# A change to a kernel

A Trainium2 kernel in raw Bass. Each change is traced through the code before it is run; then its result is given, and at the end why.

## The inputs

From the reference program:

~~~python
D_MODEL = 1024
BATCH = 1
SEQ = 1024
DEPTH = 1
CHUNK = 64
Q_BLOCK = 128
PLE_DIM = 256
D_FF = 4 * D_MODEL
EPS = 1e-6
GLA_HEADS = 4
GLA_DK = D_MODEL // 16
GLA_DV = D_MODEL // 8
GLA_GATE_RANK = 16
GLA_TAU = 16.0
GLA_WIDTH = GLA_HEADS * GLA_DV
MLA_HEADS = 8
MLA_NOPE = 64
MLA_ROPE = 32
MLA_V = 64
MLA_QK = MLA_NOPE + MLA_ROPE
MLA_Q_RANK = 256
MLA_KV_RANK = 128
MLA_WIDTH = MLA_HEADS * MLA_V
ROPE_THETA = 10000.0
D_MIX = GLA_WIDTH + MLA_WIDTH
IN_SPLITS = (GLA_HEADS * GLA_DK, GLA_HEADS * GLA_DK, GLA_WIDTH, GLA_GATE_RANK,
             GLA_WIDTH, MLA_Q_RANK, MLA_KV_RANK, MLA_ROPE)
D_IN = (GLA_HEADS * GLA_DK * 2 + GLA_WIDTH * 2 + GLA_GATE_RANK
        + MLA_Q_RANK + MLA_KV_RANK + MLA_ROPE)
POOL_WINDOWS = (2, 4, 8, 16)
N_POOL_GROUPS = len(POOL_WINDOWS)
POOL_WIDTH = D_MODEL // 2
POOL_GC = POOL_WIDTH // N_POOL_GROUPS
HEAD_DIM = 64
N_Q_HEADS = (D_MODEL // 2) // HEAD_DIM
N_KV_HEADS = 2
GROUP = N_Q_HEADS // N_KV_HEADS
WINDOW = 128
BLOCK = 128
def setup_inputs(seed=0):
    out = dict(first_inputs(seed))
    for name, value in second_inputs(seed + 1).items():
        if name != "x":
            out[name + "_2"] = value
    return out
def setup_inputs(seed=0):
    import zlib
    import numpy as np
    out = dict(_drawn_inputs(seed))
    spreads = {}
    factors = {'gla_gate_b': 2.89,
     'mla_q_norm': 6.879,
     'mla_kv_norm': 3.632,
     'qk_norm_q': 6.492,
     'qk_norm_k': 6.408,
     'ple_norm': 14.731,
     'b_ple_gate': 14.937,
     'b_in_2': 4.556,
     'attn_sinks_2': 8.0,
     'gla_gate_w2': 3.274,
     'gla_out_norm': 3.25}
    for name, (base, spread) in spreads.items():
        noise = np.random.default_rng([zlib.crc32(name.encode()), seed]).standard_normal(out[name].shape)
        drawn = base * np.exp(spread * noise) if base else spread * noise
        out[name] = __import__('jax').numpy.asarray(drawn.astype(out[name].dtype))
    for name, factor in factors.items():
        out[name] = (out[name] * factor).astype(out[name].dtype)
    return out
~~~

## The kernel

This version passes the check below. Parts that the changes do not touch are left out, as marked.

~~~python
import math
from contextlib import ExitStack
import concourse.bass as bass
import numpy as np
from concourse import mybir
F32 = mybir.dt.float32
F32R = mybir.dt.float32r
I32 = mybir.dt.int32
ACT = mybir.ActivationFunctionType
ALU = mybir.AluOpType
AX_X = mybir.AxisListType.X
P = 128
S = 1024
D = 1024
DT = D // P
HALF = 512
WIN = S // P
EPS = 1e-6
CHUNK = 64
GH, GDK, GDV, GRANK = 4, 64, 128, 16
# ... lines 21 to 26 stand in the diff
B_PP, B_WIN, B_WOUT, B_MLP1 = 0, 2, 18, 26
B_GATE, B_WIN2, B_MRG, B_WO2, B_MLP2, B_END = 90, 98, 108, 132, 140, 204
O_PP, O_WIN, O_WOUT, O_UP1, O_H1, O_GATE, O_WIN2, O_Y, O_WO2, O_UP2, O_H2 = (
    0, 2, 10, 18, 26, 58, 66, 74, 82, 90, 98)
C_ATTN, C_MLP, C_PLE, C_BPLE, C_MIXPRE, C_MIXPOST, C_MLPPRE, C_MLPPOST = range(0, 64, 8)
C_BIN, C_POOLS, C_GATEB, C_GOUT, C_QN, C_KVN, C_QKQ, C_QKK, C_SINK = 64, 90, 94, 96, 97, 99, 100, 101, 102
NCOL = 110
def build(nc, t):
    ctx = ExitStack()
    with ctx:
        base = (nc.sbuf_base + 31) // 32 * 32
        nc.bump_sbuf(int(207.75 * 1024) + base - nc.sbuf_base)
        def at(name, shape, kb, dt=F32):
            return nc.alloc_sbuf_tensor_at(name, shape, dt, offset=base + int(kb * 1024))
        def sem(name):
            return ctx.enter_context(nc.semaphore(name))
        XB, PB, QB_, WB, TB, RB, CB = 0, 32, 96, 160, 184, 192, 204
        X = at("X", [P, DT, S], XB)
        opP_hi, opP_lo = at("opP_hi", [P, DT, S], PB, F32R), at("opP_lo", [P, DT, S], PB + 32, F32R)
        opQ_hi, opQ_lo = at("opQ_hi", [P, DT, S], QB_, F32R), at("opQ_lo", [P, DT, S], QB_ + 32, F32R)
        w_stage = at("w_stage", [P, 2, 1024], WB)
        w_hi, w_lo = at("w_hi", [P, 2, 1024], WB + 8, F32R), at("w_lo", [P, 2, 1024], WB + 16, F32R)
        T = at("T", [P, 2, S], TB)
# ... lines 50 to 52 left out
        ones = at("ones", [P, P], CB)
        ident = at("ident", [P, P], CB + 0.5)
        col = at("col", [P, NCOL], CB + 1)
        small = at("small", [P, 64], CB + 1.5)
        eps_c, one_c, halfpi_c = small[:, 0:1], small[:, 1:2], small[:, 2:3]
# ... lines 58 to 60 left out
        Z = at("Z", [P, 16, S], QB_)
# ... lines 62 to 72 left out
        SC = at("SC", [P, 2, 2, WIN, P], XB + 16)
        reset = at("reset", [P, S], XB + 16)
# ... lines 75 to 98 stand in the diff
        swk = at("swk", [P, S], QB_ + 48)
        kpad = at("kpad", [P, P + S], QB_ + 52)
# ... lines 101 to 113 left out
        ps = ctx.enter_context(nc.psum_tensor("ps", [P, 8, HALF], F32))
        def banks(a, n):
            return ps[:, a:a + n, :].rearrange("p a b -> p (a b)")
        w_landed = [sem("w_landed0"), sem("w_landed1")]
        w_hi_done, w_lo_done = sem("w_hi_done"), sem("w_lo_done")
        mm_done, evac_done = sem("mm_done"), sem("evac_done")
# ... lines 120 to 126 stand in the diff
        relu_sq = sem("relu_sq")
        pp_back, gated, pp_used, x_upd = sem("pp_back"), sem("gated"), sem("pp_used"), sem("x_upd")
        y_stored = sem("y_stored")
        g = {n: sem("gla_" + n) for n in (
# ... lines 131 to 139 stand in the diff
        fin, x2_spilled = sem("fin"), sem("x2_spilled")
        def bc(ap, shape):
            return ap.to_broadcast(shape)
        class Link:
            def __init__(self, eng, steps):
                self.eng, self.steps, self.n = eng, steps, 0
            def __call__(self, ins):
# ... lines 147 to 152 stand in the diff
                    body(i * 2 + (b0 + j), i + b0 // 2, i * 2 + (n0 + j), j)
        block = ctx.enter_context(nc.Block())
        @block.sync
        def _(sp):
            def load(b, turn, n, slot):
                if not (isinstance(b, int) and b < 2):
                    sp.wait_ge(w_lo_done, b - 1)
                sp.dma_start(w_stage[:, slot, :], t["w_stream"][bass.ds(b * P, P), :]).then_inc(w_landed[slot], 16)
            load(0, 0, 0, 0)
            load(1, 0, 1, 1)
            stream(sp, 2, B_WOUT, load)
# ... lines 164 to 170 stand in the diff
                sp.wait_ge(m["nrm"], h * 2 + 2)
                if not isinstance(h, int) or h >= 1:
                    sp.wait_ge(m["rope"], h)
                sp.dma_start(SW[64:80, :, :], QK[80:96, slot, :, :]).then_inc(m["swap"], 16)
                sp.dma_start(SW[80:96, :, :], QK[64:80, slot, :, :]).then_inc(m["swap"], 16)
# ... lines 176 to 178 left out
            with sp.Fori(0, MH // 2 - 1) as i:
                head_weights(i * 2 + 2, 0)
                swap(i * 2 + 1, 1)
# ... lines 182 to 191 stand in the diff
            pool.dma_start(col[:, :], t["cols"]).then_inc(cst_landed, 16)
            pool.dma_start(ident[:, :], t["ident"]).then_inc(cst_landed, 16)
            pool.dma_start(p_f[:, :, :], t["pT"].rearrange("(k p) n -> p k n", p=P)).then_inc(p_landed, 16)
            for k in range(DT):
                pool.dma_start(X[:, k, :], t["xT"][k * P:(k + 1) * P, :]).then_inc(x_landed[k], 16)
# ... lines 197 to 210 left out
            pool.wait_ge(g["fin"], GH)
            pool.dma_start(wv_m[:, :], t["w_uv"]).then_inc(m["misc"], 16)
# ... lines 213 to 218 stand in the diff
            with pool.Fori(1, DT) as i:
                pool.wait_ge(pp_used, i)
                pool.wait_ge(pp_spilled, 16)
                pool.dma_start(T[:, 1, :], t["pp_spill"][bass.ds(i * P, P), :]).then_inc(pp_back, 16)
            pool.wait_ge(x_upd, DT)
# ... lines 224 to 259 left out
        def _(act):
# ... lines 261 to 272 left out
            def square(src, norm, n, waited=False):
                if not waited:
                    square_free(norm, n)
# ... lines 276 to 283 stand in the diff
            def inverse_root(norm, users_done):
# ... lines 285 to 287 left out
                act.activation(R[:, :], R[:, :], ACT.Exp, scale=-0.5).then_inc(r_done, 1)
# ... lines 289 to 322 left out
            for h in range(GH):
# ... lines 324 to 327 left out
                act.wait_ge(g["nst"], h + 1)
                root = head_root[h]
                link(act.activation(root, banks(2 * h, 2), ACT.Ln, scale=1.0 / GDV, bias=eps_c))
                act.activation(root, root, ACT.Exp, scale=-0.5).then_inc(g["rn"], 1)
# ... lines 332 to 337 stand in the diff
            for a, width in ((0, 256), (1, 128)):
# ... lines 339 to 404 stand in the diff
                act.wait_ge(evac_done, b + 1)
# ... lines 406 to 507 left out
            with act.Fori(0, 4) as i:
                for j in range(2):
                    for q in range(3):
                        o = 3 * j + q
                        next_high(i * 6 + (B_MRG + o), i * 3 + (B_MRG + o) // 2, o % 2)
                        if q < 2:
                            act.wait_ge(evac_done, i * 6 + (B_MRG + o + 1))
                            settle()
                            act.activation(T[:, q, :], T[:, q, :], ACT.Sigmoid,
                                           bias=one(col, i * 2 + (C_BIN + 10 + 8 * q + j))).then_inc(s["sig"], 1)
# ... lines 518 to 547 left out
        def _(v):
            link = Link(v, dve_step)
            def w_low(b, turn, slot):
                v.wait_ge(w_hi_done, b + 1)
                v.tensor_tensor(w_lo[:, slot, :], w_stage[:, slot, :], w_hi[:, slot, :].bitcast(F32), ALU.subtract)\
# ... lines 553 to 560 stand in the diff
                v.wait_ge(operand_hi, n + (count + 1))
                h = tile(hi, n).bitcast(F32)
                if cbase is None:
                    ins = v.tensor_tensor(tile(lo, n), src, h, ALU.subtract)
                else:
                    ins = v.scalar_tensor_tensor(tile(lo, n), src, one(col, n + cbase), h, ALU.mult, ALU.subtract)
                ins.then_inc(operand_ready, 1)
# ... lines 568 to 664 left out
            for h in range(GH):
                o, gr = Z[:, 4 + h, :], Z[:, 12 + h, :]
                v.wait_ge(g["rn"], h + 1)
                link(v.scalar_tensor_tensor(o, o, col[:, C_GOUT:C_GOUT + 1], head_root[h], ALU.mult, ALU.mult))
                v.wait_ge(g["sig"], h + 1)
# ... lines 670 to 675 stand in the diff
                v.wait_ge(m["r"], a + 1)
# ... lines 677 to 680 left out
                v.sem_inc(m["lat"], 1)
            v.wait_ge(m["misc"], 64)
            v.wait_ge(m["stat"], 2)
            rows = slice(64, 96)
# ... lines 685 to 694 left out
            pi32 = float(np.nextafter(np.float32(math.pi), np.float32(0)))
            v.tensor_scalar(ang[rows, :], ang[rows, :], pi32, -pi32, ALU.min, ALU.max).then_inc(m["angle"], 1)
# ... lines 697 to 772 stand in the diff
                add_square(1, n)
# ... lines 774 to 869 left out
                    v.tensor_tensor(z, z, sw, ALU.add).then_inc(s["rope"], 1)
                else:
                    v.wait_ge(s["zero"], 1)
                    v.tensor_tensor(kpad[:, P:P + S], Z2[:, 8, :], swk[:, :], ALU.add).then_inc(s["rope"], 1)
# ... lines 874 to 884 left out
                v.tensor_reduce(m8, S2[:, :, :], AX_X, ALU.max).then_inc(s["sc"], 1)
                v.wait_ge(s["sc"], n * 5 + 2)
                v.tensor_tensor(m8, m8, sink, ALU.max).then_inc(s["sc"], 1)
                v.wait_ge(s["sc"], n * 5 + 3)
                v.tensor_scalar(nm8, m8, -1.0, None, ALU.mult).then_inc(s["sc"], 1)
                v.wait_ge(s["sc"], n * 5 + 4)
                v.tensor_tensor(m8, sink, m8, ALU.subtract).then_inc(s["mx"], 1)
                v.wait_ge(s["exp"], n * 9 + 9)
                v.tensor_tensor(r8, d8, e8, ALU.add).then_inc(s["sc"], 1)
# ... lines 894 to 963 left out
            for k in range(DT):
                link(v.scalar_tensor_tensor(X[:, k, :], X[:, k, :], col[:, C_MLPPOST + k:C_MLPPOST + k + 1], R[:, :],
                                            ALU.mult, ALU.mult))
                v.wait_ge(x_landed[k], 48)
# ... lines 968 to 979 stand in the diff
                                           start=(x == 0 and weight is wh and operand is hi),
                                           stop=(x == len(ks) - 1 and weight is wl))
# ... lines 982 to 992 stand in the diff
                if norm:
# ... lines 994 to 1072 left out
            for h in range(GH):
                pr, r = h // 2, slice(64 * (h % 2), 64 * (h % 2) + 64)
                for w in range(WIN):
                    dst = banks(2 * h, 2)[:, w * P:(w + 1) * P]
# ... lines 1077 to 1090 left out
            for a, src in ((0, SQ[:, 0, :]), (1, SW[:, 0, :])):
                pe.wait_ge(m["sq"], 3)
                for half in range(2):
                    mm = pe.matmul(ps[:, 2 * a + half, :], ones[:, :], src[:, half * HALF:(half + 1) * HALF], start=True, stop=True)
# ... lines 1095 to 1186 stand in the diff
                    for off, hi, lo, ready in ((0, ahi, alo, lambda k: a0 + k + 1),
                                               (8, hhi, hlo, lambda k: gi * 8 + (h0 + k + 1))):
# ... lines 1189 to 1283 left out
    q, k, v, low, r, cq, ckv, kr = np.split(w_in, np.cumsum([256, 256, 512, 16, 512, 256, 128]), axis=1)
    z = np.zeros((D, 48), np.float32)
    misc = np.concatenate([low, z, kr, z[:, :32]], axis=1)
# ... lines 1287 to 1302 left out
    stream = np.concatenate(
        pp + [blocks(np.concatenate([cq, ckv, misc, q, k, v, r], axis=1)), blocks(w_out)]
        + mlp(f["w_mlp_up"][0], f["w_mlp_down"][0]) + [blocks(f["w_ple_gate"][0])]
        + [blocks(np.concatenate([w2[:, :512], q2, w2[:, 1024:1280]], axis=1))] + merge
        + [blocks(f["w_out_2"][0])] + mlp(f["w_up_2"][0], f["w_down_2"][0]), axis=0)
# ... lines 1308 to 1314 left out
    cols = np.concatenate(
        [vec(f[n][0]) for n in ("attn_norm", "mlp_norm", "ple_norm", "b_ple_gate")]
        + [vec(f[n][0]) for n in ("g_mix_pre_2", "g_mix_post_2", "g_mlp_pre_2", "g_mlp_post_2")]
        + [vec(np.concatenate([b2[:512], bq, b2[1024:]])), vec(f["pool_scale_2"][0]), vec(f["gla_gate_b"][0]),
           vec(f["gla_out_norm"][0]), vec(f["mla_q_norm"][0]), vec(f["mla_kv_norm"][0]),
           vec(f["qk_norm_q"][0]), vec(f["qk_norm_k"][0]), np.broadcast_to(f["attn_sinks_2"][0][None], (P, 8))], axis=1)
# ... lines 1321 to 1326 left out
    inv = (10000.0 ** (-np.arange(0, 32, 2, dtype=np.float32) / np.float32(32))).astype(np.float32)
# ... lines 1328 to 1361 left out
~~~

## The check

Each version is built for the chip and then run in the instruction-level simulator with its race detector on. The run must end, and the outputs must be finite and agree with the reference within bounds. A version can fail by a data race, a semaphore race, a deadlock, NaN or inf, wrong values, a read of memory that it has not written, or a refusal by the build. The simulator fills memory that was never written with NaN and refuses most reads of bytes that still belong to an earlier tile.

## Change 1, to the kernel above

~~~diff
--- before.py
+++ after.py
@@ -21,6 +21,9 @@
 NCH = S // CHUNK
 MH, NOPE, ROPE, QKD = 8, 64, 32, 96
 LEVELS = [32, 16, 8, 4, 2, 1]
+PIECES = [(qt, c0, min((qt + 1) * P - c0, HALF)) for qt in range(WIN) for c0 in range(0, (qt + 1) * P, HALF)]
+PIECES_T = [(half, kt, max(half * HALF, kt * P), (half + 1) * HALF - max(half * HALF, kt * P))
+            for half in range(2) for kt in range(4 * half + 4)]
 HD, NQ, NKV = 64, 8, 2
 POOL_W = (2, 4, 8, 16)
 NEG = -1e30
@@ -75,24 +78,23 @@
         decay = small[:, 8:40]
         head_root = [KE[:, 0, :], KE[:, 1, :], E[:, 0, :], E[:, 1, :]]
         head_gate = [Bc[:, 0, :], Bc[:, 1, :], QX[:, 0, :], QX[:, 1, :]]
-        QK = at("QK", [P, 2, 2, S], PB)
-        SQ = at("SQ", [P, 2, S], PB + 16)
-        SW = at("SW", [P, 2, S], PB + 24)
-        RR = at("RR", [P, 2, S], PB + 32)
-        CT, SN = at("CT", [P, S], PB + 40), at("SN", [P, S], PB + 44)
-        PR = at("PR", [P, 2, S], PB + 48)
-        PT = at("PT", [P, 2, S], PB + 56)
-        VM = at("VM", [P, WIN, 512], XB)
-        OT = at("OT", [P, WIN, 512], XB + 16)
+        QK = at("QK", [P, 2, 2, S], XB)
+        SQ = at("SQ", [P, 2, S], XB + 16)
+        SW = at("SW", [P, 2, S], XB + 24)
+        RR = at("RR", [P, 2, S], PB)
+        CT, SN = at("CT", [P, S], PB + 8), at("SN", [P, S], PB + 12)
+        PT = at("PT", [P, 4, HALF], PB + 32)
+        VA = at("VA", [P, 2, WIN, P], PB + 40)
         wq_h = at("wq_h", [P, 2, 192], QB_ + 16)
         wk_h = at("wk_h", [P, 2, 64], QB_ + 17.5)
         wv_m = at("wv_m", [P, 512], QB_ + 18)
         freq = at("freq", [P, 1], QB_ + 20)
         sgn = at("sgn", [P, 1], QB_ + 20.03125)
+        mrow = at("mrow", [P, P], QB_ + 20.5)
         pos_i = at("pos_i", [P, S], QB_ + 24, I32)
-        ang, kf, ki = at("ang", [P, S], PB + 16), at("kf", [P, S], PB + 20), at("ki", [P, S], PB + 24, I32)
-        nmx = small[:, 40:44]
-        den = small[:, 44:48]
+        ang, kf, ki = at("ang", [P, S], XB + 16), at("kf", [P, S], XB + 20), at("ki", [P, S], XB + 24, I32)
+        mx8 = small[:, 40:48]
+        mxb = small[:, 48:52]
         Z2 = at("Z2", [P, 10, S], QB_)
         tabC, tabS = at("tabC", [P, S], QB_ + 40), at("tabS", [P, S], QB_ + 44)
         swq = at("swq", [P, 4, S], QB_)
@@ -120,7 +122,7 @@
         operand_hi, operand_ready = sem("operand_hi"), sem("operand_ready")
         sq_done, ssq_done, stat_done, r_done = sem("sq_done"), sem("ssq_done"), sem("stat_done"), sem("r_done")
         x_landed = [sem(f"x_landed{k}") for k in range(DT)]
-        x_back = [sem(f"x_back{k}") for k in range(DT)]
+        x_back = [sem("x_back0"), sem("x_back1")]
         p_landed, cst_landed, ones_set = sem("p_landed"), sem("cst_landed"), sem("ones_set")
         pp_mm, pp_evac, pp_spilled = sem("pp_mm"), sem("pp_evac"), sem("pp_spilled")
         act_step, dve_step, pool_step = sem("act_step"), sem("dve_step"), sem("pool_step")
@@ -131,9 +133,8 @@
             "consts", "logit", "lin", "soft", "cum", "exps", "kdec", "tr", "trc", "upd", "states",
             "lexp", "lq", "lk", "lmm", "lcp", "out", "oraw", "sq", "nst", "rn", "sig", "fin")}
         m = {n: sem("mla_" + n) for n in (
-            "w0", "w1", "misc", "stat", "r", "lat", "vmm", "vev", "tab", "proj", "pev", "krot", "sq", "nst",
-            "rr", "nrm", "swap", "rope", "qk", "mx", "exp", "tr", "trc", "pv", "ofree", "otr", "otc",
-            "done", "sfree", "inv", "pfree", "prepfree", "angle", "sin")}
+            "w0", "w1", "misc", "consts", "stat", "r", "lat", "tab", "angle", "sin", "job", "jev", "sq", "rr", "nrm",
+            "swap", "swn", "rope", "scores", "corner", "red", "mx", "st", "exp", "pv", "inv", "ofree", "krot")}
         s = {n: sem("swa_" + n) for n in (
             "consts", "z", "pool", "ptmp", "pmm", "y", "vtr", "vtc", "zero", "swap", "rope", "blk", "qk", "sc", "mx",
             "exp", "den", "tra", "tca", "trb", "tcb", "pv", "on", "otr", "otc", "spill", "sig", "mrg", "mt")}
@@ -147,6 +148,8 @@
                 ins.then_inc(self.steps, 1)
                 self.n += 1
                 self.eng.wait_ge(self.steps, self.n)
+        def tile(ap, n):
+            return ap[:, n, :] if isinstance(n, int) else ap[:, bass.ds(n, 1), :].rearrange("p a b -> p (a b)")
         def stream(eng, b0, n, body, n0=0):
             with eng.Fori(0, n // 2) as i:
                 for j in range(2):
@@ -164,7 +167,7 @@
             sp.wait_ge(g["fin"], GH)
             def head_weights(h, slot):
                 if not isinstance(h, int) or h >= 2:
-                    sp.wait_ge(m["proj"], h * 4 - 4)
+                    sp.wait_ge(m["job"], h * 12 - 20)
                 sp.dma_start(wq_h[:, slot, :], t["w_uq"][bass.ds(h * P, P), :]).then_inc(m[f"w{slot}"], 16)
                 sp.dma_start(wk_h[:, slot, :], t["w_uk"][bass.ds(h * P, P), :]).then_inc(m[f"w{slot}"], 16)
             def swap(h, slot):
@@ -182,10 +185,18 @@
                 head_weights(i * 2 + 3, 1)
                 swap(i * 2 + 2, 0)
             swap(MH - 1, 1)
-            sp.wait_ge(m["done"], 4)
-            for k in range(DT):
-                sp.dma_start(X[:, k, :], t["xT"][k * P:(k + 1) * P, :]).then_inc(x_back[k], 16)
-            stream(sp, B_WOUT + 2, B_END - B_WOUT - 2, load)
+            sp.wait_ge(m["st"], 12 * MH + 1)
+            def residual(k, turn, slot):
+                if not isinstance(k, int):
+                    sp.wait_ge(x_back[slot], turn * 16)
+                sp.dma_start(tile(X, k), t["xT"][bass.ds(k * P, P), :]).then_inc(x_back[slot], 16)
+            residual(0, 0, 0)
+            residual(1, 0, 1)
+            with sp.Fori(0, 3) as i:
+                for j in range(2):
+                    load(i * 2 + (B_WOUT + 2 + j), None, None, j)
+                    residual(i * 2 + (2 + j), i + 1, j)
+            stream(sp, B_WOUT + 8, B_END - B_WOUT - 8, load)
         @block.gpsimd
         def _(pool):
             link = Link(pool, pool_step)
@@ -213,6 +224,20 @@
             pool.dma_start(freq[64:96, :], t["freq"]).then_inc(m["misc"], 16)
             pool.dma_start(sgn[64:96, :], t["sgn"]).then_inc(m["misc"], 16)
             pool.dma_start(pos_i[64:96, :], t["positions"].partition_broadcast(ROPE)).then_inc(m["misc"], 16)
+            pool.memset(QK[96:97, :, 1, :], -1.0).then_inc(m["consts"], 1)
+            pool.wait_ge(m["consts"], 1)
+            pool.memset(VA[:, 0, :, 64:128], 1.0).then_inc(m["consts"], 1)
+            pool.wait_ge(m["consts"], 2)
+            pool.memset(VA[:, 1, :, 0:64], 1.0).then_inc(m["consts"], 1)
+            pool.wait_ge(m["consts"], 3)
+            pool.memset(mrow[0:1, 0:64], 0.0).then_inc(m["consts"], 1)
+            pool.wait_ge(m["consts"], 4)
+            pool.memset(mrow[0:1, 64:128], NEG).then_inc(m["consts"], 1)
+            pool.wait_ge(m["tab"], 2)
+            with pool.Fori(0, MH) as h:
+                pool.wait_ge(m["swap"], h * 32 + 32)
+                pool.tensor_tensor(SW[64:96, :, :], SW[64:96, :, :], bc(SN[64:96, :].unsqueeze(1), [ROPE, 2, S]), ALU.mult)\
+                    .then_inc(m["swn"], 1)
             pool.wait_ge(pp_spilled, 16)
             pool.wait_ge(operand_ready, O_H1 + 32)
             pool.dma_start(T[:, 1, :], t["pp_spill"][0:P, :]).then_inc(pp_back, 16)
@@ -276,8 +301,6 @@
                 act.activation(sqs[:, :], src, ACT.Square).then_inc(sq_done, 1)
             def one(ap, n):
                 return ap[:, n:n + 1] if isinstance(n, int) else ap[:, bass.ds(n, 1)]
-            def tile(ap, n):
-                return ap[:, n, :] if isinstance(n, int) else ap[:, bass.ds(n, 1), :].rearrange("p a b -> p (a b)")
             def high(hi, src, cbase, n):
                 settle()
                 act.activation(tile(hi, n), src, ACT.Copy, scale=one(col, n + cbase)).then_inc(operand_hi, 1)
@@ -332,6 +355,8 @@
             for h in range(GH):
                 act.activation(head_gate[h], Z[:, 12 + h, :], ACT.Sigmoid).then_inc(g["sig"], 1)
             act.wait_ge(g["fin"], GH)
+            for k in range(4):
+                act.activation(opP_hi[:, 4 + k, :], Z[:, 12 + k, :], ACT.Copy).then_inc(operand_hi, 1)
             act.activation(SQ[:, 0, :], Z[:, 0, :], ACT.Square).then_inc(m["sq"], 1)
             act.activation(SQ[:, 1, :], Z[:, 1, :], ACT.Square).then_inc(m["sq"], 1)
             act.activation(SW[:, 0, :], Z[:, 2, :], ACT.Square).then_inc(m["sq"], 1)
@@ -339,66 +364,62 @@
                 act.wait_ge(m["stat"], a + 1)
                 link(act.activation(RR[:, a, :], banks(2 * a, 2), ACT.Ln, scale=1.0 / width, bias=eps_c))
                 act.activation(RR[:, a, :], RR[:, a, :], ACT.Exp, scale=-0.5).then_inc(m["r"], 1)
-            for w in range(WIN):
-                act.wait_ge(m["vmm"], w + 1)
-                act.activation(VM[:, w, :], ps[:, 4 + w % 2, :], ACT.Copy).then_inc(m["vev"], 1)
             act.wait_ge(m["angle"], 1)
             act.activation(SN[64:96, :], ang[64:96, :], ACT.Sin).then_inc(m["sin"], 1)
             link(act.activation(CT[64:96, :], ang[64:96, :], ACT.Abs))
             act.activation(CT[64:96, :], CT[64:96, :], ACT.Sin, scale=-1.0, bias=halfpi_c[64:96, :]).then_inc(m["sin"], 1)
-            def prep(h, slot, part):
-                if part < 4:
-                    a, hf = part // 2, part % 2
-                    rows = QKD if a == 0 else NOPE
-                    act.wait_ge(m["proj"], h * 4 + part + 1)
-                    if part == 0:
-                        act.wait_ge(m["prepfree"], h + 1)
-                    act.activation(QK[0:rows, slot, a, hf * HALF:(hf + 1) * HALF], ps[0:rows, 7, :], ACT.Copy)\
-                       .then_inc(m["pev"], 1)
-                    if part == 3:
+            def evacuate(h, slot, j):
+                bank, half = 6 + j % 2, slice(j % 2 * HALF, (j % 2 + 1) * HALF)
+                act.wait_ge(m["job"], h * 12 + (j + 1))
+                if j < 4:
+                    rows = QKD if j < 2 else NOPE
+                    act.activation(QK[0:rows, slot, j // 2, half], ps[0:rows, bank, :], ACT.Copy).then_inc(m["jev"], 1)
+                    if j == 3:
                         act.activation(QK[64:96, slot, 1, :], Z[64:96, 3, :], ACT.Copy).then_inc(m["krot"], 1)
-                        act.wait_ge(m["pev"], h * 8 + 4)
                         act.wait_ge(m["krot"], h + 1)
-                        act.activation(SQ[0:QKD, :, :], QK[0:QKD, slot, :, :], ACT.Square).then_inc(m["sq"], 1)
+                    if j % 2 == 1:
+                        act.wait_ge(m["jev"], h * 12 + (j + 1))
+                        act.activation(SQ[0:QKD, j // 2, :], QK[0:QKD, slot, j // 2, :], ACT.Square).then_inc(m["sq"], 1)
+                elif j < 6:
+                    act.activation(VA[:, slot, 4 * (j - 4):4 * (j - 3), 64 * slot:64 * slot + 64],
+                                   ps[:, bank, 0:256].rearrange("p (a b) -> p a b", a=4), ACT.Copy).then_inc(m["jev"], 1)
                 else:
-                    a, hf = part // 2 - 2, part % 2
-                    dst = RR[0:QKD, a, hf * HALF:(hf + 1) * HALF]
-                    act.wait_ge(m["nst"], h * 4 + part - 3)
-                    if part == 4 and (not isinstance(h, int) or h):
-                        act.wait_ge(m["nrm"], h * 2)
-                    act.activation(dst, ps[0:QKD, 7, :], ACT.Ln, scale=1.0 / QKD, bias=eps_c[0:QKD, :])\
-                       .then_inc(m["pev"], 1)
-                    act.wait_ge(m["pev"], h * 8 + part + 1)
-                    act.activation(dst, dst, ACT.Exp, scale=-0.5).then_inc(m["rr"], 1)
-            def soft(u, qt, slot):
-                width = (qt + 1) * P
-                act.wait_ge(m["mx"], u + 1)
-                act.wait_ge(m["pfree"], u + 1)
-                act.activation(PR[:, slot, 0:width], banks(2 * slot, 2)[:, 0:width], ACT.Exp, scale=1.0 / math.sqrt(QKD),
-                               bias=nmx[:, slot:slot + 1], accum_out=den[:, slot:slot + 1]).then_inc(m["exp"], 1)
+                    a = (j - 6) // 2
+                    act.activation(RR[0:QKD, a, half], ps[0:QKD, bank, :], ACT.Ln, scale=1.0 / QKD, bias=eps_c[0:QKD, :])\
+                       .then_inc(m["jev"], 1)
+                    if j == 9:
+                        act.wait_ge(m["jev"], h * 12 + 10)
+                        act.activation(RR[0:QKD, :, :], RR[0:QKD, :, :], ACT.Exp, scale=-0.5).then_inc(m["rr"], 1)
+            def rows_in(h, slot, more, r):
+                act.wait_ge(m["job"], h * 12 + (12 + (10 if more else 0) + r + 1))
+                act.activation(QK[96:97, slot, 0, r * HALF:(r + 1) * HALF], ps[0:1, 6 + r, :], ACT.Copy).then_inc(m["jev"], 1)
+            def head(h, slot, more):
+                if more:
+                    for j in range(10):
+                        evacuate(h + 1, 1 - slot, j)
+                for r in range(2):
+                    rows_in(h, slot, more, r)
+                for u, (half, kt, q0, width) in enumerate(PIECES_T):
+                    act.wait_ge(m["st"], h * 12 + (u + 2))
+                    act.wait_ge(m["pv"], h * 12 + (u + 1))
+                    act.activation(PT[:, u % 4, 0:width], ps[:, 2 + u % 2, 0:width], ACT.Exp, scale=1.0 / math.sqrt(QKD))\
+                       .then_inc(m["exp"], 1)
             act.wait_ge(m["tab"], 2)
-            act.sem_inc(m["pfree"], 2)
-            act.sem_inc(m["prepfree"], 2)
+            act.wait_ge(m["consts"], 5)
             act.sem_inc(m["exp"], 2)
             act.wait_ge(m["lat"], 3)
-            for part in range(8):
-                prep(0, 0, part)
-            def head_pair(i, last):
-                for j in range(2):
-                    h = i * 2 + j
-                    for qt in range(8):
-                        soft(h * 8 + qt, qt, qt % 2)
-                        if not (last and j == 1):
-                            prep(h + 1, 1 - j, qt)
-            with act.Fori(0, MH // 2 - 1) as i:
-                head_pair(i, False)
-            head_pair(MH // 2 - 1, True)
-            for f in range(4):
-                act.wait_ge(m["otr"], f + 1)
-                act.activation(Z[:, 8 + f, :], banks(2 * (f % 2), 2), ACT.Copy).then_inc(m["otc"], 1)
-            act.wait_ge(m["done"], 4)
-            for k in range(DT):
-                act.wait_ge(m["otc"], min(k + 1, 4))
+            for j in range(10):
+                evacuate(0, 0, j)
+            act.wait_ge(m["jev"], 10)
+            act.sem_inc(m["jev"], 2)
+            head(0, 0, True)
+            with act.Fori(0, 3) as i:
+                head(i * 2 + 1, 1, True)
+                head(i * 2 + 2, 0, True)
+            head(7, 1, False)
+            act.wait_ge(m["rope"], MH)
+            for k in range(4):
+                act.wait_ge(m["ofree"], 4 * k + 6)
                 act.activation(opP_hi[:, k, :], Z[:, 8 + k, :], ACT.Copy).then_inc(operand_hi, 1)
             def wout_step(b, turn, n, slot):
                 next_high(b, turn, slot)
@@ -553,8 +574,6 @@
                  .then_inc(w_lo_done, 1)
             def next_low(b, turn, slot):
                 w_low(b + 1, turn, 1 - slot)
-            def tile(ap, n):
-                return ap[:, n, :] if isinstance(n, int) else ap[:, bass.ds(n, 1), :].rearrange("p a b -> p (a b)")
             def one(ap, n):
                 return ap[:, n:n + 1] if isinstance(n, int) else ap[:, bass.ds(n, 1)]
             def low(hi, lo, src, count, n, cbase=None):
@@ -670,6 +689,10 @@
                 link(v.tensor_tensor(gr, gr, head_gate[h], ALU.mult))
                 v.tensor_tensor(gr, gr, o, ALU.mult).then_inc(g["fin"], 1)
             v.wait_ge(g["fin"], GH)
+            for k in range(4):
+                v.wait_ge(operand_hi, O_WOUT + k + 1)
+                v.tensor_tensor(opP_lo[:, 4 + k, :], Z[:, 12 + k, :], opP_hi[:, 4 + k, :].bitcast(F32), ALU.subtract)\
+                 .then_inc(operand_ready, 1)
             v.wait_ge(m["sq"], 2)
             v.tensor_tensor(SQ[:, 0, :], SQ[:, 0, :], SQ[:, 1, :], ALU.add).then_inc(m["lat"], 1)
             for a, tiles in ((0, (0, 1)), (1, (2,))):
@@ -697,76 +720,73 @@
             v.wait_ge(m["sin"], 2)
             v.tensor_scalar(SN[rows, :], SN[rows, :], sgn[rows, :], None, ALU.mult).then_inc(m["tab"], 1)
             v.sem_inc(m["tab"], 1)
-            def prep(h, slot, part):
-                if part == 5 or part == 7:
-                    a = part // 2 - 2
-                    v.wait_ge(m["rr"], h * 4 + part - 3)
+            def normalise(h, slot):
+                v.wait_ge(m["rr"], h + 1)
+                for a in range(2):
                     qk = QK[0:QKD, slot, a, :]
                     gain = col[0:QKD, C_QKQ + a:C_QKQ + a + 1]
                     v.scalar_tensor_tensor(qk, qk, gain, RR[0:QKD, a, :], ALU.mult, ALU.mult).then_inc(m["nrm"], 1)
-                if part == 7:
-                    v.wait_ge(m["nrm"], h * 2 + 2)
-                    v.wait_ge(m["swap"], h * 32 + 32)
-                    qk = QK[rows, slot, :, :]
-                    v.tensor_tensor(SW[rows, :, :], SW[rows, :, :], bc(SN[rows, :].unsqueeze(1), [ROPE, 2, S]), ALU.mult)\
-                     .then_inc(m["angle"], 1)
-                    v.tensor_tensor(qk, qk, bc(CT[rows, :].unsqueeze(1), [ROPE, 2, S]), ALU.mult).then_inc(m["angle"], 1)
-                    v.wait_ge(m["angle"], h * 2 + 3)
-                    v.tensor_tensor(qk, qk, SW[rows, :, :], ALU.add).then_inc(m["rope"], 1)
-            def unit_a(h, qt, slot):
-                u, width = h * 8 + qt, (qt + 1) * P
-                sc = banks(2 * slot, 2)
-                v.wait_ge(m["qk"], u + 1)
-                v.memset(sc[0:64, width - 64:width], NEG).then_inc(m["sfree"], 1)
-                v.wait_ge(m["sfree"], u * 3 + 1)
-                v.tensor_reduce(nmx[:, 2 + slot:3 + slot], sc[:, 0:width], AX_X, ALU.max).then_inc(m["sfree"], 1)
-                v.wait_ge(m["sfree"], u * 3 + 2)
-                v.tensor_scalar(nmx[:, slot:slot + 1], nmx[:, 2 + slot:3 + slot], -1.0 / math.sqrt(QKD), None, ALU.mult)\
-                 .then_inc(m["mx"], 1)
-                v.sem_inc(m["sfree"], 1)
-            def unit_b(h, qt, slot):
-                u, width = h * 8 + qt, (qt + 1) * P
-                nb = (width + HALF - 1) // HALF
-                for q in range(nb):
-                    cnt = sum((x + 4) // 4 for x in range(qt)) + q
-                    v.wait_ge(m["tr"], h * 12 + cnt + 1)
-                    w = min(HALF, width - q * HALF)
-                    v.tensor_copy(PT[:, slot, q * HALF:q * HALF + w], ps[:, 4 + q, 0:w]).then_inc(m["trc"], 1)
-                v.wait_ge(m["exp"], u + 3)
-                v.reciprocal(den[:, 2 + slot:3 + slot], den[:, slot:slot + 1]).then_inc(m["inv"], 1)
-            def unit_c(h, qt, slot):
-                u = h * 8 + qt
-                v.wait_ge(m["pv"], u + 1)
-                v.wait_ge(m["inv"], u + 1)
-                v.tensor_scalar(OT[:, qt, bass.ds(h * 64, 64)], ps[:, 6, qt * 64:(qt + 1) * 64], den[:, 2 + slot:3 + slot],
-                                None, ALU.mult).then_inc(m["ofree"], 1)
-            v.sem_inc(m["trc"], 1)
-            v.sem_inc(m["ofree"], 1)
+            def rotate(h, slot):
+                qk = QK[rows, slot, :, :]
+                v.wait_ge(m["nrm"], h * 2 + 2)
+                v.wait_ge(m["swap"], h * 32 + 32)
+                v.tensor_tensor(qk, qk, bc(CT[rows, :].unsqueeze(1), [ROPE, 2, S]), ALU.mult).then_inc(m["angle"], 1)
+                v.wait_ge(m["angle"], h + 2)
+                v.wait_ge(m["swn"], h + 1)
+                v.tensor_tensor(qk, qk, SW[rows, :, :], ALU.add).then_inc(m["rope"], 1)
+            def maximum(h, u):
+                qt, c0, width = PIECES[u]
+                sc = ps[:, u % 2, 0:width]
+                v.wait_ge(m["scores"], h * 12 + (u + 1))
+                if c0 + width == (qt + 1) * P:
+                    v.memset(sc[0:64, width - 64:width], NEG).then_inc(m["corner"], 1)
+                    v.wait_ge(m["corner"], h * 8 + (qt + 1))
+                dst = mx8[:, qt:qt + 1] if c0 == 0 else mxb[:, qt - 4:qt - 3]
+                v.tensor_reduce(dst, sc, AX_X, ALU.max).then_inc(m["red"], 1)
+            def output(h, n, slot, half):
+                o, sums = slice(64 * slot, 64 * slot + 64), slice(64 - 64 * slot, 128 - 64 * slot)
+                v.wait_ge(m["pv"], h * 12 + (8 if half == 0 else 16))
+                v.wait_ge(m["ofree"], h * 2 + (2 + half))
+                v.reciprocal(T[o, half, 0:HALF], ps[sums, 4 + half, :]).then_inc(m["inv"], 1)
+                v.wait_ge(m["inv"], h * 2 + (1 + half))
+                dst = Z[o, 8 + n, half * HALF:(half + 1) * HALF] if isinstance(n, int) else \
+                    Z[o, bass.ds(n + 8, 1), half * HALF:(half + 1) * HALF].rearrange("p a b -> p (a b)")
+                v.tensor_tensor(dst, ps[o, 4 + half, :], T[o, half, 0:HALF], ALU.mult).then_inc(m["ofree"], 1)
+            def head(h, n, n_before, slot, first, more):
+                for u in range(12):
+                    maximum(h, u)
+                    if u == 3:
+                        v.wait_ge(m["red"], h * 12 + 6)
+                        v.sem_inc(m["mx"], 1)
+                    if u == 5 and not first:
+                        output(h - 1, n_before, 1 - slot, 1)
+                v.wait_ge(m["red"], h * 12 + 14)
+                v.tensor_tensor(mx8[:, 4:8], mx8[:, 4:8], mxb, ALU.max).then_inc(m["mx"], 1)
+                if more:
+                    normalise(h + 1, 1 - slot)
+                output(h, n, slot, 0)
+                if more:
+                    rotate(h + 1, 1 - slot)
+            v.sem_inc(m["red"], 2)
+            v.sem_inc(m["ofree"], 2)
             v.wait_ge(m["lat"], 3)
-            for part in range(8):
-                prep(0, 0, part)
-            def head_pair(i, last):
-                for j in range(2):
-                    h = i * 2 + j
-                    for qt in range(8):
-                        unit_a(h, qt, qt % 2)
-                        unit_b(h, qt, qt % 2)
-                        unit_c(h, qt, qt % 2)
-                        if not (last and j == 1):
-                            prep(h + 1, 1 - j, qt)
-            with v.Fori(0, MH // 2 - 1) as i:
-                head_pair(i, False)
-            head_pair(MH // 2 - 1, True)
-            v.wait_ge(m["otr"], 4)
-            v.sem_inc(m["done"], 4)
-            for k in range(DT):
-                low(opP_hi, opP_lo, Z[:, 8 + k, :], O_WOUT - 0, k)
+            normalise(0, 0)
+            rotate(0, 0)
+            head(0, 0, None, 0, True, True)
+            with v.Fori(0, 3) as i:
+                head(i * 2 + 1, i, i, 1, False, True)
+                head(i * 2 + 2, i + 1, i, 0, False, True)
+            head(7, 3, 3, 1, False, False)
+            output(7, 3, 1, 1)
+            for k in range(4):
+                v.wait_ge(operand_hi, O_WOUT + 5 + k)
+                v.tensor_tensor(opP_lo[:, k, :], Z[:, 8 + k, :], opP_hi[:, k, :].bitcast(F32), ALU.subtract)\
+                 .then_inc(operand_ready, 1)
             zero_squares(1)
-            for k in range(DT):
-                v.wait_ge(x_back[k], 16)
             def wout_step(b, turn, n, slot):
                 next_low(b, turn, slot)
                 v.wait_ge(mm_done, b + 1)
+                v.wait_ge(x_back[slot], turn * 16 - (B_WOUT * 8 - 16))
                 v.tensor_tensor(tile(X, n), tile(X, n), banks(2 * slot, 2), ALU.add).then_inc(evac_done, 1)
                 v.wait_ge(evac_done, b + 1)
                 low(opQ_hi, opQ_lo, tile(X, n), O_UP1, n, C_MLP)
@@ -968,12 +988,12 @@
                 v.tensor_tensor(X[:, k, :], X[:, k, :], Xre[:, k, :], ALU.add).then_inc(fin, 1)
         @block.tensor
         def _(pe):
-            def product(psum, wslot, wcols, hi, lo, ks, ready=None):
+            def product(psum, wslot, wcols, hi, lo, ks, ready=None, by_tile=False):
                 for x, k in enumerate(ks):
                     if ready is not None:
                         pe.wait_ge(operand_ready, ready(k))
-                    wh = w_hi[:, wslot, wcols(x)]
-                    wl = w_lo[:, wslot, wcols(x)]
+                    wh = w_hi[:, wslot, wcols(k if by_tile else x)]
+                    wl = w_lo[:, wslot, wcols(k if by_tile else x)]
                     for weight, operand in ((wh, hi), (wh, lo), (wl, hi)):
                         for half in range(2):
                             mm = pe.matmul(ps[:, psum + half, :], weight, operand[:, k, half * HALF:(half + 1) * HALF],
@@ -982,11 +1002,11 @@
                 return mm
             def wcols(x):
                 return slice(x * P, (x + 1) * P)
-            def dense(hi, lo, ready):
+            def dense(hi, lo, ready, ks=range(DT)):
                 def body(b, turn, n, slot):
                     pe.wait_ge(w_lo_done, b + 1)
                     pe.wait_ge(evac_done, b - 1)
-                    product(2 * slot, slot, wcols, hi, lo, range(DT), ready).then_inc(mm_done, 1)
+                    product(2 * slot, slot, wcols, hi, lo, ks, ready, True).then_inc(mm_done, 1)
                 return body
             def statistic(norm):
                 pe.wait_ge(ssq_done, 9 * norm + 9)
@@ -1095,92 +1115,94 @@
                 mm.then_inc(m["stat"], 1)
             pe.wait_ge(m["lat"], 3)
             pe.wait_ge(m["misc"], 64)
-            for w in range(WIN):
-                if w >= 2:
-                    pe.wait_ge(m["vev"], w - 1)
-                pe.matmul(ps[:, 4 + w % 2, :], Z[:, 2, w * P:(w + 1) * P], wv_m[:, :], start=True, stop=True).then_inc(m["vmm"], 1)
-            def prep(h, slot, part):
-                if isinstance(h, int) and h == 0 and part == 0:
-                    pass
+            pe.wait_ge(m["consts"], 5)
+            pe.wait_ge(m["r"], 2)
+            def job(g):
+                if not isinstance(g, int) or g >= 2:
+                    pe.wait_ge(m["jev"], g - 1)
+            def make(h, slot, j):
+                bank, cols = 6 + j % 2, slice(j % 2 * HALF, (j % 2 + 1) * HALF)
+                job(h * 12 + j)
+                if j == 0:
+                    pe.wait_ge(m[f"w{slot}"], (h - slot) * 16 + 32)
+                    if not isinstance(h, int) or h >= 1:
+                        pe.wait_ge(m["st"], h * 12 - 11)
+                        pe.wait_ge(m["pv"], h * 12 - 8)
+                if j < 2:
+                    for k in range(2):
+                        mm = pe.matmul(ps[0:QKD, bank, :], wq_h[:, slot, k * QKD:(k + 1) * QKD], Z[:, k, cols],
+                                       start=(k == 0), stop=(k == 1))
+                elif j < 4:
+                    mm = pe.matmul(ps[0:NOPE, bank, :], wk_h[:, slot, :], Z[:, 2, cols], start=True, stop=True)
+                elif j < 6:
+                    for x in range(4):
+                        w = 4 * (j - 4) + x
+                        mm = pe.matmul(ps[:, bank, x * 64:(x + 1) * 64], Z[:, 2, w * P:(w + 1) * P],
+                                       wv_m[:, bass.ds(h * 64, 64)], start=True, stop=True)
                 else:
-                    pe.wait_ge(m["pev"], h * 8 + part)
-                if part < 4:
-                    a, hf = part // 2, part % 2
-                    cols = slice(hf * HALF, (hf + 1) * HALF)
-                    if part == 0:
-                        pe.wait_ge(m[f"w{slot}"], (h - slot) * 16 + 32)
-                    if a == 0:
-                        for k in range(2):
-                            mm = pe.matmul(ps[0:QKD, 7, :], wq_h[:, slot, k * QKD:(k + 1) * QKD], Z[:, k, cols],
-                                           start=(k == 0), stop=(k == 1))
-                    else:
-                        mm = pe.matmul(ps[0:NOPE, 7, :], wk_h[:, slot, :], Z[:, 2, cols], start=True, stop=True)
-                    mm.then_inc(m["proj"], 1)
-                else:
-                    a, hf = part // 2 - 2, part % 2
-                    pe.wait_ge(m["sq"], h + 4)
-                    pe.matmul(ps[0:QKD, 7, :], ones[0:QKD, 0:QKD], SQ[0:QKD, a, hf * HALF:(hf + 1) * HALF],
-                              start=True, stop=True).then_inc(m["nst"], 1)
-            def qk(h, hslot, qt, slot):
-                u, width = h * 8 + qt, (qt + 1) * P
-                pe.wait_ge(m["rope"], h + 1)
-                pe.wait_ge(m["exp"], u + 1)
-                for a in range(0, width, HALF):
-                    n = min(HALF, width - a)
-                    mm = pe.matmul(banks(2 * slot, 2)[:, a:a + n], QK[0:QKD, hslot, 0, qt * P:(qt + 1) * P],
-                                   QK[0:QKD, hslot, 1, a:a + n], start=True, stop=True)
-                mm.then_inc(m["qk"], 1)
-                if qt == 7:
-                    pe.wait_ge(m["qk"], u + 1)
-                    pe.sem_inc(m["prepfree"], 1)
-            def tr(h, qt, slot):
-                u, width = h * 8 + qt, (qt + 1) * P
-                pe.wait_ge(m["exp"], u + 3)
-                before = sum((x + 4) // 4 for x in range(qt))
-                for q in range((width + HALF - 1) // HALF):
-                    cnt = before + q
-                    pe.wait_ge(m["trc"], h * 12 + (before + 1))
-                    for kt in range(4 * q, min(4 * q + 4, qt + 1)):
-                        mm = pe.transpose(ps[:, 4 + q, (kt - 4 * q) * P:(kt - 4 * q + 1) * P], PR[:, slot, kt * P:(kt + 1) * P],
-                                          ident[:, :])
-                    mm.then_inc(m["tr"], 1)
-                pe.wait_ge(m["tr"], h * 12 + before + (width + HALF - 1) // HALF)
-                pe.sem_inc(m["pfree"], 1)
-            def pv(h, qt, slot):
-                u, width = h * 8 + qt, (qt + 1) * P
-                before = sum((x + 4) // 4 for x in range(qt)) + (width + HALF - 1) // HALF
-                pe.wait_ge(m["trc"], h * 12 + (before + 1))
-                pe.wait_ge(m["ofree"], u + 1)
-                for kt in range(qt + 1):
-                    mm = pe.matmul(ps[:, 6, qt * 64:(qt + 1) * 64], PT[:, slot, kt * P:(kt + 1) * P],
-                                   VM[:, kt, bass.ds(h * 64, 64)], start=(kt == 0), stop=(kt == qt))
-                mm.then_inc(m["pv"], 1)
-            pe.wait_ge(m["vev"], WIN)
-            for part in range(8):
-                prep(0, 0, part)
-            def head_pair(i, last):
-                for j in range(2):
-                    h = i * 2 + j
-                    qk(h, j, 0, 0)
-                    for qt in range(8):
-                        if qt < 7:
-                            qk(h, j, qt + 1, (qt + 1) % 2)
-                        if not (last and j == 1):
-                            prep(h + 1, 1 - j, qt)
-                        tr(h, qt, qt % 2)
-                        pv(h, qt, qt % 2)
-            with pe.Fori(0, MH // 2 - 1) as i:
-                head_pair(i, False)
-            head_pair(MH // 2 - 1, True)
-            pe.wait_ge(m["ofree"], 8 * MH + 1)
-            for f in range(4):
-                if f >= 2:
-                    pe.wait_ge(m["otc"], f - 1)
-                for w in range(WIN):
-                    mm = pe.transpose(banks(2 * (f % 2), 2)[:, w * P:(w + 1) * P], OT[:, w, f * P:(f + 1) * P], ident[:, :])
-                mm.then_inc(m["otr"], 1)
-            pe.wait_ge(m["otc"], 4)
-            stream(pe, B_WOUT, 8, dense(opP_hi, opP_lo, lambda k: O_WOUT + k + 1))
+                    a = (j - 6) // 2
+                    pe.wait_ge(m["sq"], h * 2 + (4 + a))
+                    mm = pe.matmul(ps[0:QKD, bank, :], ones[0:QKD, 0:QKD], SQ[0:QKD, a, cols], start=True, stop=True)
+                mm.then_inc(m["job"], 1)
+            def scores_of(h, slot, u):
+                qt, c0, width = PIECES[u]
+                if u == 0:
+                    pe.wait_ge(m["rope"], h + 1)
+                pe.wait_ge(m["red"], h * 12 + (u + 1))
+                pe.matmul(ps[:, u % 2, 0:width], QK[0:QKD, slot, 0, qt * P:(qt + 1) * P],
+                          QK[0:QKD, slot, 1, c0:c0 + width], start=True, stop=True).then_inc(m["scores"], 1)
+            def maxima(h, more, r):
+                g = h * 12 + (12 + (10 if more else 0) + r)
+                job(g)
+                pe.wait_ge(m["mx"], h * 2 + (r + 1))
+                for x in range(4):
+                    mm = pe.transpose(ps[0:1, 6 + r, x * P:(x + 1) * P], mx8[:, 4 * r + x:4 * r + x + 1], ident[:, :])
+                mm.then_inc(m["job"], 1)
+            def scores_t(h, slot, more, u):
+                half, kt, q0, width = PIECES_T[u]
+                if kt == 0:
+                    pe.wait_ge(m["jev"], h * 12 + (12 + (10 if more else 0) + half + 1))
+                pe.wait_ge(m["exp"], h * 12 + (u + 1))
+                diagonal = q0 == kt * P
+                mm = pe.matmul(ps[:, 2 + u % 2, 0:width], QK[0:QKD + 1, slot, 1, kt * P:(kt + 1) * P],
+                               QK[0:QKD + 1, slot, 0, q0:q0 + width], start=True, stop=not diagonal)
+                if diagonal:
+                    mm = pe.matmul(ps[:, 2 + u % 2, 0:64], mrow[0:1, :], ones[0:1, 0:64], start=False, stop=True)
+                mm.then_inc(m["st"], 1)
+            def values(h, slot, u):
+                half, kt, q0, width = PIECES_T[u]
+                if kt == 0:
+                    pe.wait_ge(m["ofree"], h * 2 + (1 + half))
+                pe.wait_ge(m["exp"], h * 12 + (u + 3))
+                c0 = q0 - half * HALF
+                pe.matmul(ps[:, 4 + half, c0:c0 + width], VA[:, slot, kt, :], PT[:, u % 4, 0:width],
+                          start=(kt == 0), stop=(kt == 4 * half + 3)).then_inc(m["pv"], 1)
+            def head(h, slot, more):
+                for u in range(12):
+                    scores_of(h, slot, u)
+                    if more and u < 10:
+                        make(h + 1, 1 - slot, u)
+                for r in range(2):
+                    maxima(h, more, r)
+                scores_t(h, slot, more, 0)
+                scores_t(h, slot, more, 1)
+                for u in range(12):
+                    if u + 2 < 12:
+                        scores_t(h, slot, more, u + 2)
+                    values(h, slot, u)
+            pe.sem_inc(m["st"], 1)
+            pe.sem_inc(m["pv"], 4)
+            for j in range(10):
+                make(0, 0, j)
+            pe.wait_ge(m["job"], 10)
+            pe.sem_inc(m["job"], 2)
+            head(0, 0, True)
+            with pe.Fori(0, 3) as i:
+                head(i * 2 + 1, 1, True)
+                head(i * 2 + 2, 0, True)
+            head(7, 1, False)
+            pe.wait_ge(m["exp"], 12 * MH + 2)
+            stream(pe, B_WOUT, 8, dense(opP_hi, opP_lo, lambda k: O_WOUT + (k + 4) % 8 + 1, (4, 5, 6, 7, 0, 1, 2, 3)))
             def mlp(b0, norm, ahi, alo, a0, hhi, hlo, h0):
                 statistic(norm)
                 with pe.Fori(0, 4) as gi:
~~~

### Trace

1. Hunks in order.
- PIECES and PIECES_T are added, two 12-entry tables.
- Layout: QK, SQ, SW, ang, kf, ki move to XB; RR, CT, SN, PT and the new VA go to PB; mrow, mx8, mxb are new.
- x_back shrinks to 2 semaphores; the `m` list is rewritten; `tile` is hoisted.
- SP: new `job` threshold, residual reload interleaved with loads.
- Pool: five memsets and a per-head SW*SN.
- ACT: early opP_hi tiles 4-7, `evacuate`, `rows_in`, `head`.
- DVE: early opP_lo, `normalise`, `rotate`, `maximum`, `output`.
- PE: `by_tile`, jobs on banks 6/7, scores on 0/1, transposed scores on 2/3, values on 4/5, reordered wout.

2. Layout in KiB. QK is 16 (XB 0-16), SQ 16-24, SW 24-32. In PB: RR 0-8, CT 8-12, SN 12-16, PT 32-40, VA 40-48. Early opP_hi tiles 4-7 lie at PB 16-32 and opP_lo 4-7 at PB 48-64, so nothing live is hit. mrow at QB 20.5-21 is in old Z[5], clear of sgn at 20.03 and pos_i at 24. ang/kf overlay SQ and ki overlays SW[:,0]; DVE first waits `m["stat"], 2`, so the PE reads are over, and ACT refills SQ only after `act.wait_ge(m["tab"], 2)`. Other GLA buffers stand in left-out lines; the new writers wait for `g["fin"], GH`.

3. Arithmetic. Is the transposed softmax the same? QK row 96 holds -1 on the key side and the row maximum on the query side, so K=97 gives s - max. The mask `mrow` (0 for keys 0-63, NEG for 64-127) times `ones[0:1, 0:64]` hits the first 64 queries of a diagonal tile. That matches the memset `sc[0:64, width - 64:width]`. Its start=False lands on columns just written, whose bits are set, so it adds. The matmul with stop writes only 64 columns; the Trainium skill's PSUM page says last_mm has no observable effect on hardware. VA puts values in one half and ones in the other, so sums appear on the other 64 partitions.

4. Piece counts. PIECES: qt 0-3 give one each, qt 4-7 two each, 12 in all; only the last piece of a qt is masked, so `corner` rises 8 per head, matching `h * 8 + (qt + 1)`. PIECES_T: 4 + 8 = 12. In half 0, kt=0 has width 512 and start; later kt are sub-columns. Half 1 likewise, stop at kt=7.

5. Jobs. First head: g=0..9, then `job` and `jev` each get +2 after waiting 10, giving 12. Head 0 makes g=12..21: g=12 needs jev 11, g=14 needs 13, the evacuation of 12 on the same bank. Maxima are g=22, 23; `rows_in` waits job 23, 24; scores_t waits jev 23, 24. Head 6: make 84-93, maxima 94, 95. Head 7, more=False: g=96, 97, waiting jev 95, 96. Bank parity equals g parity throughout. Closed.

6. Scores. `red` starts at 2; scores_of(u) waits h*12+u+1, which is the reduce of u-2. Head 0, u=0 and 1 pass at 2. DVE at u=3 waits red h*12+6, four reduces, then mx 2h+1; the second mx follows red h*12+14. Could head h+1 overwrite mx8 before its transpose? Maxima(h) precede scores_of(h+1) on PE, and matmuls complete in program order per the Trainium skill's TensorE page; DVE waits `scores`.

7. Transposed stage. st base 1, exp base 2, pv base 4. scores_t(u) waits exp h*12+u+1 = exp of u-2 on that bank. Exp(u) waits st h*12+u+2 and pv h*12+u+1 = value of u-4 for PT slot u%4. values(u) waits exp h*12+u+3. Head 7, u=11: st 97, pv 96, exp 98. Exact.

8. Output. ofree base 2. output(h,0) waits 2h+2, output(h,1) 2h+3; values half 0 wait 2h+1, after output(h-1,0); half 1 wait 2h+2, after output(h-1,1). pv waits h*12+8 and +16 equal 4 plus 4 or 12. Is there a cycle? output(h-1,1) sits at u=5 of head h, and PE has issued all values(h-1) before scores_of(h). output(h,0) follows the last mx increment and normalise(h+1), whose rr comes from ACT before rows_in. rotate(h+1) follows, then PE's next scores_of. No cycle. n: h=1→0, h=2→1, h=7→3; n_before likewise right.

9. Reuse in head preparation. make(h,0) waits st 12h-11 = 1+12(h-1) and pv 12h-8 = 4+12(h-1), so QK and VA of h-2 are free. RR for h+1 is written after PE issued scores_of(h), which waited rope h+1, after normalise(h). sq: 3+2h+a+1 = `h * 2 + (4 + a)`. Weights: job 12h-20 = 12(h-2)+4, after the last wq/wk use. Swap h waits rope h; Pool waits swap 32h+32; DVE waits swn h+1 and angle h+2 (1 earlier, one per head). Good.

10. Operand legality. The memset of QK[96:97] and the copy from ps[0:1] start on quadrant bounds; Pool touches only SBUF. `reciprocal` moves 64 partitions between 0 and 64 with one input; the following multiply uses `o` for both inputs. Pool's SW and SN both start at 64. mx8, all VA halves, both mrow halves and row 96 are written before `consts` 5, `mx` or `jev` release their readers.

11. Wout operands. O_WOUT=10: early tiles 4-7 give counts 11-14, tiles 0-3 give 15-18. PE's `O_WOUT + (k + 4) % 8 + 1` gives k=4→11, k=3→18; `by_tile` selects weight column k, with start at x=0. ACT waits ofree 4k+6 (after output(2k+1,1); last 18) and rope 8 before covering RR/CT/SN. DVE covers PT/VA after pv 100. PE's exp 98 frees banks 2/3 and mx freed 0/1.

12. Residual. SP waits st 97: QK, SQ and SW have no later reader. Wout turn is i+9, so 16(i+9)-128 = 16, 32, 48, 64 on x_back[j]; SP waits for the previous landing on each, so one is in flight. Does the interleaving block? load(20) needs w_lo_done 19, residual(2) then issues; load(21) needs 20, given by next_low in step 18 before its X wait. load(24) needs 23, from step 21; residual(6) follows and feeds step 24. The remaining stream starts at 26 with 178 blocks. No cycle.

13. Nothing found. The riskiest new access is opP_lo and opP_hi sharing PB with live attention buffers; it closes with `act.wait_ge(m["rope"], MH)` and the pv wait of `output(7, 3, 1, 1)`. Left-out uses of removed names remain a small risk. The forecast is that the version passes.

Verdict before the run: it passes the check (chance of passing: 80 in 100).

### Result

The version passed the check.

## Why change 1 passed

A near version failed with a semaphore race:

~~~text
SemaphoreRace: Activation (I-701) waits for semaphore $170 mla_job >= 9, which can be met by PE (I-5054) (incremented it to 9) and also by PE (I-5058) (incremented it to 12): on hardware the wait may pass after either.
~~~

From that version to this one:

~~~diff
--- before.py
+++ after.py
@@ -411,4 +411,5 @@
             for j in range(10):
                 evacuate(0, 0, j)
+            act.wait_ge(m["jev"], 10)
             act.sem_inc(m["jev"], 2)
             head(0, 0, True)
@@ -1194,4 +1195,5 @@
             for j in range(10):
                 make(0, 0, j)
+            pe.wait_ge(m["job"], 10)
             pe.sem_inc(m["job"], 2)
             head(0, 0, True)
~~~

The easiest place to break is the handover from `make(0, 0, j)` to the numbering by `h * 12`. Ten matmul jobs raise `job` to 10, and `pe.sem_inc(m["job"], 2)` lifts it to 12.

`pe.wait_ge(m["job"], 10)` holds that increment until all ten jobs have completed. The twin `act.wait_ge(m["jev"], 10)` only repeats a wait that `evacuate(0, 0, 9)` already makes under `if j == 9`.

The near version lacks both added lines. Its message shows ACT's `job >= 9` met by I-5054, which raised it to 9, and by I-5058, which raised it to 12. I-5058 is likely the bare `sem_inc`.

`make(0, 0, 9)` waits only for `jev` 8 and for an `sq` count that job 3's square already meets, so eight jobs are sure to be complete when the increment is reached. Then 8 + 2 = 10 could release the evacuation of job 8 before its matmul has filled bank 6.

The deciding rule comes from the Trainium skill's PSUM page: a sequencer instruction waits only for earlier instructions to be dispatched, so its increment is no completion signal unless it is a drain or stands behind a drain or a wait for their completion. The message confirms the ambiguity for `job`. For `jev` the near version has no such fault, because `evacuate(0, 0, 9)` waits for `jev` 10 before the increment is reached.

On a chip. No chip run of this version is shown, and a pass in the simulator leaves that open.

The trace in hindsight. The forecast was right. Step 5 decided the counts: it noted "each get +2 after waiting 10" and checked the numbering, but never asked what the wait on `job` prevents, so the real risk was only half closed.

Step 4 is false where it says "later kt are sub-columns. Half 1 likewise": in half 1, kt 0 to 4 are all 512 wide, and only kt 5, 6 and 7 narrow, to 384, 256 and 128.

Step 2 rested on left-out lines for the GLA buffers, and step 13 for uses of removed names. The pass settles both doubts for the simulator.

To carry over. When a bare `sem_inc` skips numbers on a semaphore that engine instructions also increment, check, on each engine that does so, that for every wait that does not count it, it is ordered after that wait or after the increments that the wait counted; a wait for their full count before it gives the latter.
